# A change to a kernel

A Trainium2 kernel in raw Bass. Each change is traced through the code before it is run; then its result is given, and at the end why.

## The inputs

From the reference program:

~~~python
D_MODEL = 1024
BATCH = 1
SEQ = 512
DEPTH = 1
HEAD_DIM = 64
RWKV_HEADS = 16
RWKV_DIM = RWKV_HEADS * HEAD_DIM
DECAY_LORA = 64
AAA_LORA = 64
GATE_LORA = 160
GN_EPS = HEAD_DIM * 1e-5
RWKV_IN = 3 * RWKV_DIM + DECAY_LORA + AAA_LORA + GATE_LORA
DIL_GROUPS = ((128, 1), (512, 4), (2048, 16))
HEADS_PER_GROUP = 4
ATTN_HEADS = 3 * HEADS_PER_GROUP
ATTN_DIM = ATTN_HEADS * HEAD_DIM
ATTN_OUT_DIM = HEADS_PER_GROUP * HEAD_DIM
IN_SPLITS = (RWKV_DIM, RWKV_DIM, RWKV_DIM, DECAY_LORA, AAA_LORA, GATE_LORA,
             ATTN_DIM, ATTN_DIM, ATTN_DIM, D_MODEL, D_MODEL)
N_IN = RWKV_IN + 3 * ATTN_DIM + 2 * D_MODEL
MEM_LEN = 256
XATTN_HEADS = 4
XATTN_HEAD_DIM = D_MODEL // XATTN_HEADS
FFN_DIM = 4 * D_MODEL
NORM_EPS = 1e-6
DEPTH_2 = 2
F_WIDTH = D_MODEL
F_GROUP_DIM = 128
F_GROUPS = F_WIDTH // F_GROUP_DIM
RET_HEADS = 4
RET_DK = D_MODEL // RET_HEADS
RET_DV = D_MODEL // RET_HEADS
RET_QK = RET_HEADS * RET_DK
RET_V = RET_HEADS * RET_DV
CHUNK = 128
N_MOD = 6
def setup_inputs(seed=0):
    out = dict(first_inputs(seed))
    for name, value in second_inputs(seed + 1).items():
        if name != "x":
            out[name + "_2"] = value
    return out
def setup_inputs(seed=0):
    import zlib
    import numpy as np
    out = dict(_drawn_inputs(seed))
    spreads = {}
    factors = {'norm_mix_g': 3.945,
     'w2': 3.452,
     'a0': 4.133,
     'k_k': 5.35,
     'k_a': 3.173,
     'gn_w': 8.0,
     'gn_b': 8.0,
     'norm_x_g': 8.0,
     'norm_mem_g': 8.0,
     'norm_ffn_g': 3.089,
     'norm1_g_2': 7.319,
     'norm2_g_2': 6.045,
     'conv_b_2': 6.457,
     'final_g_2': 2.843}
    for name, (base, spread) in spreads.items():
        noise = np.random.default_rng([zlib.crc32(name.encode()), seed]).standard_normal(out[name].shape)
        drawn = base * np.exp(spread * noise) if base else spread * noise
        out[name] = __import__('jax').numpy.asarray(drawn.astype(out[name].dtype))
    for name, factor in factors.items():
        out[name] = (out[name] * factor).astype(out[name].dtype)
    return out
~~~

## The kernel

This version passes the check below. Parts that the changes do not touch are left out, as marked.

~~~python
from contextlib import ExitStack
import numpy as np
import concourse.bass as bass
from concourse import mybir
P = 128
F32 = mybir.dt.float32
F32R = mybir.dt.float32r
ALU = mybir.AluOpType
ACT = mybir.ActivationFunctionType
AX_X = mybir.AxisListType.X
D = 1024
S = 512
M = 256
KT = D // P
TC = S // P
# ... lines 16 to 19 left out
XH = 4
# ... lines 21 to 25 left out
BANKS = 4
# ... lines 27 to 49 left out
class Plan:
    def __init__(self):
        self.tiles, self.stages, self.source, self.conv, self.splits = [], {}, [], [], {}
# ... lines 53 to 55 left out
    def plain(self, name, weight, layer, col, n, row=0, k=KT, src="A1"):
        start, per = len(self.tiles), UNIT // P
        for j in range(n):
            blocks = []
            for i in range(k):
                b = j * k + i
                if b % per == 0:
                    self.unit("blocks", weight, layer, row, col, k, b, min(per, n * k - b))
                blocks.append((len(self.source) - 1, P * (b % per), i))
            self.tiles.append(dict(blocks=blocks, src=src, rows=False))
        self.stages[name] = (start, len(self.tiles))
    def pairs(self, name, one, other, n):
        start = len(self.tiles)
        for j in range(n):
            for weight, layer, col, src in (one, other):
                u = self.unit("blocks", weight, layer, 0, col + P * j, KT, 0, KT)
                self.tiles.append(dict(blocks=[(u, P * i, i) for i in range(KT)], src=src, rows=False))
        self.stages[name] = (start, len(self.tiles))
    def token_major(self, name, weight, layer, col, cols, token_tiles, src="A1"):
        start = len(self.tiles)
        for c0 in range(0, cols, 512):
            w = min(512, cols - c0)
            per = UNIT // w
            us = [self.unit("rows", weight, layer, per * P * q, col + c0, w, per) for q in range(KT // per)]
            for t in range(token_tiles):
                self.tiles.append(dict(blocks=[(us[i // per], w * (i % per), i) for i in range(KT)], src=src,
                                       rows=True, width=w, token=t, col=c0))
        self.stages[name] = (start, len(self.tiles))
    def beside_attention(self, first, last):
        for t in range(self.stages[first][0], self.stages[last][1]):
            self.tiles[t]["bank"] = BANKS - 1
    def place(self):
        on, uses, nxt = {}, [0] * BANKS, 0
        for t, T in enumerate(self.tiles):
            b = T.setdefault("bank", nxt)
            nxt = (b + 1) % BANKS
            uses[b] += 1
            T["use"], T["previous"] = uses[b], on.get(b)
            on[b] = t
            T["on"] = dict(on)
    def split(self, name, buf, n, free_after, but=0):
        self.splits[name] = (len(self.conv), len(self.conv) + n)
        for j in range(n):
            self.conv.append((buf, j, self.stages[free_after][1] - but if free_after else 0))
def make_plan():
    p = Plan()
    p.split("n_mix", "A1", 8, None)
# ... lines 103 to 105 left out
    p.split("y_attn", "YA", 2, None)
# ... lines 107 to 110 left out
    p.split("y_rwkv", "A2", 8, None)
# ... lines 112 to 115 left out
    p.split("merged", "A1", 8, "gate_r")
    p.plain("mix_out", "w_out", 0, 0, 8)
    p.split("n_mem", "A2", 8, "rwkv_out")
    p.plain("mem_k", "xa_wkv", 0, 0, 8, src="A2")
    p.token_major("mem_v", "xa_wkv", 0, 1024, 1024, 2, src="A2")
    p.split("n_x", "A1", 8, "mix_out")
# ... lines 122 to 127 stand in the diff
        p.plain(f"up{c}", "ffn_w1", 0, P * a, n)
        p.split(f"hidden{c}", "A2", n, before)
        p.plain(f"down{c}", "ffn_w2", 0, 0, 8, row=P * a, k=n, src="A2")
        before = f"down{c}"
    for l in range(LAYERS):
        p.split(f"n1_{l}", "A1", 8, "up3" if l == 0 else "ff_in0_2")
        p.plain(f"fourier_in{l}", "w_in_2", l, 0, 8)
        p.split(f"fourier{l}", "A2", 8, before)
        p.pairs(f"fourier_out{l}", ("w_in_2", l, 5120, "A1"), ("w_fourier_2", l, 0, "A2"), 8)
        for h in range(XH):
# ... lines 138 to 141 left out
        p.split(f"ret{l}", "A2", 8, f"fourier_out{l}")
        p.pairs(f"ret_out{l}", ("w_in_2", l, 6144, "A1"), ("w_ret_2", l, 0, "A2"), 8)
        p.split(f"m{l}", "A1", 8, f"ret_out{l}", 1)
        p.plain(f"out{l}", "w_out_2", l, 0, 8)
        p.split(f"n2_{l}", "A1", 8, f"out{l}")
        before = f"ret_out{l}"
        for c, (a, n) in enumerate(chunks_of(FF2)):
            p.pairs(f"ff_in{l}_{c}", ("ffn_up_2", l, P * a, "A1"), ("ffn_up_2", l, P * (FF2 + a), "A1"), n)
            p.split(f"ff{l}_{c}", "A2", n, before)
# ... lines 151 to 156 left out
def build_program(nc, plan, ap, out):
    tiles, stages, conv, splits = plan.tiles, plan.stages, plan.conv, plan.splits
    n_units = len(plan.source)
    last_block = {}
    for t, T in enumerate(tiles):
        for i, (u, _, _) in enumerate(T["blocks"]):
            last_block[u] = (t, i)
    UNIT_FREE, within = {}, 0
    for u in sorted(last_block):
        t, i = last_block[u]
        if i == len(tiles[t]["blocks"]) - 1:
# ... lines 168 to 172 left out
    with ctx:
# ... lines 174 to 176 left out
        def sem(name):
            if name not in sems:
                sems[name] = ctx.enter_context(nc.semaphore(name))
            return sems[name]
# ... lines 181 to 196 left out
        banks = [ctx.enter_context(nc.psum_tensor(f"bank{i}", [P, 512], F32)) for i in range(8)]
        free_at = [0]
        def take(*shape):
            n = 1
            for x in shape:
                n *= x
            a = arena[:, free_at[0]:free_at[0] + n]
            free_at[0] += n
            assert free_at[0] <= ARENA, (free_at[0], ARENA)
            if len(shape) == 2:
                return a.rearrange("p (a b) -> p a b", b=shape[1])
            if len(shape) == 3:
                return a.rearrange("p (a b c) -> p a b c", b=shape[1], c=shape[2])
            return a
# ... lines 211 to 251 left out
        PT = take(1280)
# ... lines 253 to 256 left out
        YB = take(KT, S)
# ... lines 258 to 261 left out
        XQ = YB
        XP = take(TC, M)
        XPT = take(2, S)
        x_stat = take(TC, 4)
# ... lines 266 to 309 left out
            return tiles[t]["bank"]
        def evacuated(eng, t):
            eng.wait_ge(sem(f"bank_free{bank_of(t)}"), tiles[t]["use"])
        def all_evacuated(eng, stage):
            for t in tiles[stages[stage][1] - 1]["on"].values():
# ... lines 315 to 318 left out
        NOW = list(range(stages["qk1"][0], stages["v1"][1])), list(range(stages["lora"][0], stages["rkv0"][1]))
# ... lines 320 to 323 left out
        def slot_tiles(it, part):
            ts = NOW[0] + NOW[1]
# ... lines 326 to 329 left out
                for i, (u, _, _) in enumerate(tiles[t]["blocks"]):
# ... lines 331 to 392 left out
        for l in range(LAYERS):
            if l:
                REQUESTS += [(stages[f"ff_out{l - 1}_{len(chunks_of(FF2)) - 1}"][1] - 1, TC)]
            for hd in range(XH):
                before = f"ret_k{l}_{hd + 1}" if hd + 1 < XH else f"ret_g{l}_{hd}"
                REQUESTS += [(stages[before][1] - 1, TC)]
            REQUESTS += [(stages[f"out{l}"][1] - 1, TC)]
        REQUESTS += [(len(tiles) - 1, TC)]
        @block.sync
        def _(sp):
            first_up = min(u for u, _, _ in tiles[stages["up0"][0]]["blocks"])
# ... lines 404 to 419 left out
        def _(pool):
            done = [0]
            def low_weights(end):
                for u in range(done[0], min(end, n_units)):
# ... lines 424 to 427 left out
                    for c in range(0, UNIT, UNIT // 4):
                        cols = slice(c, c + UNIT // 4)
                        ins = nc.gpsimd.tensor_tensor(w_lo[:, k, cols], w_raw[:, k, cols], w_hi[:, k, cols].bitcast(F32),
                                                      ALU.subtract)
                    ins.then_inc(sem("w_low"), 1)
                done[0] = max(done[0], min(end, n_units))
            nc.gpsimd.memset(exponent[:], -0.5).then_inc(sem("exponent_set"), 1)
            pool.wait_ge(sem("exponent_set"), 1)
            for r, (t, cols) in enumerate(REQUESTS):
                low_weights(max(u for u, _, _ in tiles[t]["blocks"]) + 1 + AHEAD if t is not None else AHEAD)
                pool.wait_ge(sem("stats_ready"), r + 1)
                if r >= 2:
                    pool.wait_ge(sem("spread"), r - 1)
# ... lines 441 to 444 left out
        def _(pe):
            seen = {"low": 0, "weights": 0}
            def tile(t, first_conv, n=S, only=None):
                T = tiles[t]
                if T["previous"] is not None and not only:
                    evacuated(pe, T["previous"])
                src = acts[T["src"]]
                dst = banks[bank_of(t)]
                for i, (u, col, k) in enumerate(T["blocks"]):
                    if only is not None and i != only:
                        continue
                    if u + 1 > seen["weights"]:
                        pe.wait_ge(sem("w_low"), u + 1)
                        seen["weights"] = u + 1
                    if first_conv + k + 1 > seen["low"]:
                        pe.wait_ge(sem("low_done"), first_conv + k + 1)
                        seen["low"] = first_conv + k + 1
                    s = u % RING
                    first, last = i == 0, i == len(T["blocks"]) - 1
                    if T["rows"]:
                        w = T["width"]
                        xs = [src[:, q, k, T["token"] * P:(T["token"] + 1) * P] for q in range(2)]
                        wh, wl = w_hi[:, s, col:col + w], w_lo[:, s, col:col + w]
                        o = dst[:, 0:w]
                        nc.tensor.matmul(o, xs[0], wh, start=first, stop=False)
                        nc.tensor.matmul(o, xs[0], wl, start=False, stop=False)
                        mm = nc.tensor.matmul(o, xs[1], wh, start=False, stop=last)
                    else:
                        wh, wl = w_hi[:, s, col:col + P], w_lo[:, s, col:col + P]
                        xh, xl = src[:, 0, k, 0:n], src[:, 1, k, 0:n]
                        o = dst[:, 0:n]
                        nc.tensor.matmul(o, wh, xh, start=first, stop=False)
                        nc.tensor.matmul(o, wh, xl, start=False, stop=False)
                        mm = nc.tensor.matmul(o, wl, xh, start=False, stop=last)
                    if last_block[u] == (t, i) and not last:
                        mm.then_inc(sem("unit_used"), 1)
                if last:
                    mm.then_inc(sem("tile_done"), 1)
# ... lines 483 to 492 left out
            def sum_last(name, n=S):
                s = squares_before(name) + KT - 1
                pe.wait_ge(sem("sq_used"), s)
                pe.wait_ge(sem("stats_ready"), requests[0])
                for c in range(n // P):
                    cols = slice(c * P, (c + 1) * P)
                    nc.tensor.matmul(banks[5][:, c:c + 1], square_sum[:, cols], ones[:, 0:1], start=(c == 0), stop=False,
                                     skip_group_check=True)
                pe.wait_ge(sem("sq_ready"), s + 1)
                for c in range(n // P):
                    cols = slice(c * P, (c + 1) * P)
                    mm = nc.tensor.matmul(banks[5][:, c:c + 1], squares[:, s % 2, cols], ones[:, 0:1], start=False,
                                          stop=True, skip_group_check=True)
                mm.then_inc(sem("sq_used"), 1)
            def spread(bank, n=S, per=1, first=0, again=False):
                requests[0] += not again
                r = requests[0] - 1
                pe.wait_ge(sem("inverse_ready"), r + 1)
                for c in range(n // P):
                    for i in range(per):
                        w = P // per
                        at = first + per * c + i
                        mm = nc.tensor.matmul(bank[w * i:w * (i + 1), c * P:(c + 1) * P],
# ... lines 516 to 525 stand in the diff
                    tile(t, splits[split][0], n)
                if norm:
                    sum_last(norm)
                    spread(banks[4])
            def pair_stage(name, one, other, done=0):
                t0, t1 = stages[name]
                for t in range(t0 + done, t1):
                    tile(t, splits[(one, other)[(t - t0) % 2]][0])
            pe.wait_ge(sem("ld_table"), 16)
            for j in range(KT):
# ... lines 536 to 542 stand in the diff
            def scores(it):
                hh, c = it // TC, it % TC
                if it >= 1:
                    pe.wait_ge(sem("att_scored"), it)
                else:
                    pe.wait_ge(sem("low_done"), splits["n_mix"][1])
                if c == 0 and hh % 2 == 0:
                    for t in range(*stages[f"qk{hh // 2}"]):
                        evacuated(pe, t)
# ... lines 552 to 560 left out
            def turn(it):
# ... lines 562 to 564 left out
                for n, _ in enumerate(att_blocks(it)):
# ... lines 566 to 568 left out
            def weigh(it):
# ... lines 570 to 577 left out
                for n, (g, kc) in enumerate(bl):
# ... lines 579 to 582 left out
            for it in range(4 * TC + 1):
# ... lines 584 to 586 left out
                if it == 1:
                    all_evacuated(pe, "v0")
# ... lines 589 to 611 left out
            def side(name, p):
# ... lines 613 to 632 left out
                elif name in ("kb", "vb"):
                    spread(b, per=2)
# ... lines 635 to 643 left out
            n_mix = splits["n_mix"][0]
            tile(t0, n_mix)
# ... lines 646 to 648 left out
            tile(t0 + 1, n_mix)
            side("ks", 0)
            side("kb", 0)
            tile(t0 + 2, n_mix)
            side("bo", 0)
            for p in range(PAIRS):
                piece = [0]
                def pieces(n):
                    for _ in range(n):
                        if piece[0] < KT * len(beside(p)):
                            tile(beside(p)[piece[0] // KT], n_mix, only=piece[0] % KT)
# ... lines 660 to 769 left out
            t0, t1 = stages["attn_out"]
# ... lines 771 to 778 left out
            for t in range(t0 + 4, t1):
                tile(t, splits["y_attn"][0])
            stage("gate_r", "n_mix")
            stage("rwkv_out", "y_rwkv")
            for i, t in enumerate(range(*stages["mix_out"])):
                tile(t, splits["merged"][0])
                if i == 4:
                    sum_last("mem", M)
                    spread(banks[4], M)
            for t in range(*stages["mem_k"]):
# ... lines 789 to 820 stand in the diff
                for d in range(2):
                    for m in range(2):
# ... lines 823 to 829 stand in the diff
                    k = i % ADA
                    mm = nc.tensor.matmul(banks[6][:, i:i + 1], ADA_SUM[:, k * P:(k + 1) * P], ones[:, 0:1],
                                          start=True, stop=True)
                mm.then_inc(sem("ada_summed"), 1)
            for c, _ in enumerate(chunks_of(FF1)):
                for name, split in ((f"up{c}", "n_ffn"), (f"down{c}", f"hidden{c}")):
                    opened = 0
                    if name == "up0":
                        opened = 3
                        opening(name, split, opened)
                    for t in range(*stages[name]):
                        if t >= stages[name][0] + opened:
                            tile(t, splits[split][0])
                        i = t - stages["up0"][0] - 2
# ... lines 844 to 846 left out
            sum_last("final")
# ... lines 848 to 858 left out
            spread(banks[4], first=TC)
            spread(banks[7], again=True)
            for l in range(LAYERS):
# ... lines 862 to 909 left out
                for hd in range(XH):
                    n = XH * l + hd
# ... lines 912 to 920 left out
                    if hd + 1 < XH:
# ... lines 922 to 931 left out
                    if hd + 1 < XH:
# ... lines 933 to 937 left out
                    if hd + 1 < XH:
# ... lines 939 to 945 left out
                    if hd + 1 < XH:
# ... lines 947 to 949 left out
                    spread(banks[6])
                pair_stage(f"ret_out{l}", f"n1_{l}", f"ret{l}", 1)
                stage(f"out{l}", f"m{l}", norm=f"n2_{l}")
                for c, _ in enumerate(chunks_of(FF2)):
                    stage(f"ff_in{l}_{c}", f"n2_{l}", opened=0 if c else 3)
                    last = c == len(chunks_of(FF2)) - 1
                    after = "out" if l == LAYERS - 1 else f"n1_{l + 1}"
                    stage(f"ff_out{l}_{c}", f"ff{l}_{c}", norm=after if last else None)
        @block.scalar
        def _(act):
            ahead = [0]
            counts = {}
            def done(ins, signal, wait=False):
                counts[signal] = counts.get(signal, 0) + 1
                ins.then_inc(sem(signal), 1)
                if wait:
                    act.wait_ge(sem(signal), counts[signal])
            def follow(t):
                T = tiles[t]
                again = T["rows"] and tiles[t + 1]["blocks"][0][0] == T["blocks"][0][0]
                last = min(max(u for u, _, _ in T["blocks"]) + (0 if again else 2), n_units - 1)
                if t == len(tiles) - 1:
                    last = n_units - 1
                cast_to(last)
            def cast_to(last):
                while ahead[0] <= last:
                    u, k = ahead[0], ahead[0] % RING
                    act.wait_ge(sem(f"w_landed{k}"), 16 * (u // RING + 1))
                    if u >= RING:
                        unit_free(act, u - RING)
# ... lines 980 to 986 stand in the diff
                    sem(f"bank_free{bank_of(t)}"), 1)
            def high(q, shift=None, src=None):
                buf, j, free_after = conv[q]
                act.wait_ge(sem("tmp_ready"), q + 1)
                if free_after:
                    tile_done(act, free_after - 1)
                n = M if splits["n_mem"][0] <= q < splits["n_mem"][1] else S
# ... lines 994 to 999 stand in the diff
                for j, q in enumerate(range(*splits[split])):
                    high(q, None if shifts is None else shifts[:, j:j + 1])
            def square(name, j, src, n=S):
                s = squares_before(name) + j
                if s >= 2:
                    act.wait_ge(sem("sq_used"), s - 1)
# ... lines 1006 to 1014 left out
            cast_opening("qk0", 3)
            highs("n_mix")
            def take_operand(t):
                half = int(t >= stages["qk1"][0])
                j, T = t - stages[f"qk{half}"][0], tiles[t]
                if T["rows"]:
# ... lines 1021 to 1029 stand in the diff
            def to_raw(t, i):
                if i >= 2:
                    act.wait_ge(sem("shift_done"), i - 1)
                take_tile(t, RAW[:, i % 2, 8:8 + S])
            def take_slot(it, part):
                for t in slot_tiles(it, part):
                    if t < stages["lora"][0]:
                        take_operand(t)
                    else:
                        to_raw(t, t - stages["lora"][0])
                if slot_pieces(it, part):
                    cast_to(slot_units(it, part))
            q_attn = splits["y_attn"][0]
            def turned_out(it):
# ... lines 1044 to 1048 left out
                for i in range((nb + 3) // 4):
                    w = min(4, nb - 4 * i) * P
                    ins = nc.scalar.copy(PT[:, 512 * i:512 * i + w], banks[i][:, 0:w])
                done(ins, "att_turned")
            for it in range(4 * TC):
# ... lines 1054 to 1059 left out
                done(nc.scalar.activation(SC[:, it % 2, 0:nb * P], SC[:, it % 2, 0:nb * P], ACT.Exp,
                                          bias=att_stat[:, it % 2, 0:1], scale=1.0,
                                          accum_out=att_stat[:, it % 2, 1:2]), "att_exp")
                take_slot(it, 1)
                if it == 2 * TC + 2:
                    high(q_attn)
            follow(stages["rkv1"][0])
            act.wait_ge(sem("shift_done"), 3)
            done(nc.scalar.activation(LORA[0:64, :], LORA[0:64, :], ACT.Tanh), "lora_ready")
            turned_out(4 * TC - 1)
            for i in range(2):
                done(nc.scalar.activation(GD[:, i, :], GD[:, i, :], ACT.Sigmoid), "lora_ready")
            def raw(p, i):
                to_raw(stages[f"rkv{p}"][0] + i, 3 + 3 * p + i)
            def half_tanh(name, p, dst, bias):
                side_made(act, name, p)
                nc.scalar.activation(dst, banks[4][:], ACT.Tanh, bias=half_bias[:, bias + p:bias + p + 1],
                                     scale=0.5).then_inc(sem("side_emptied"), 1)
            def key_squares(p):
                act.wait_ge(sem("rw_kk"), p + 1)
                done(nc.scalar.activation(RK, KK, ACT.Square), "rw_kk_sq")
            def decays(p):
                act.wait_ge(sem("rw_cs"), p + 1)
                nc.scalar.activation(W, CS, ACT.Exp, scale=LOG_DECAY)
                nc.scalar.activation(WI, CS, ACT.Exp, scale=-LOG_DECAY)
                done(nc.scalar.activation(WX, WX, ACT.Exp, scale=LOG_DECAY), "rw_w")
# ... lines 1086 to 1091 left out
            def spread_a(p):
                act.wait_ge(sem("rw_a"), p + 1)
                for h in range(2):
                    r = slice(64 * h, 64 * h + 64)
                    ins = nc.scalar.copy(AXs[p % 2][r, :, 64 * h:64 * h + 64], ARs[p % 2][r, :, 0, :])
                done(ins, "rw_ax")
            half_tanh("zw", 0, SW, 0)
            half_tanh("za", 0, A_, 8)
            high(q_attn + 1)
            key_squares(0)
            follow(stages["rkv1"][0] + 1)
# ... lines 1103 to 1105 left out
            follow(stages["rkv1"][0] + 2)
            for p in range(PAIRS):
                BX, KX, VX = BXs[p % 2], KXs[p % 2], VXs[p % 2]
                more = p + 1 < PAIRS
                if not more:
                    for j, t in enumerate(beside(p - 1)):
                        take_tile(t, GATES[:, j, :], func=ACT.Sigmoid)
# ... lines 1113 to 1115 left out
                def halves(name, h, wide, compact):
# ... lines 1117 to 1119 left out
                    if wide is not None:
                        ins = nc.scalar.activation(wide[:, cs, :], src, ACT.Copy)
                    if compact is not None:
                        for i in range(2):
                            r = slice(64 * i, 64 * i + 64)
                            ins = nc.scalar.activation(compact[r, cs, :], src[r, :, 64 * i:64 * i + 64], ACT.Copy)
                    ins.then_inc(sem("rw_emptied_a"), 1)
# ... lines 1127 to 1130 left out
                if p:
                    act.wait_ge(sem("rw_yc"), p)
                    done(nc.scalar.activation(YSQ, YC, ACT.Square), "rw_ysq")
# ... lines 1134 to 1136 left out
                for l in range(1, 6):
# ... lines 1138 to 1151 left out
                    if l == 2:
# ... lines 1153 to 1155 left out
                        follow(nxt.pop(0))
                    elif l in (3, 4) and nxt:
                        follow(nxt.pop(0))
# ... lines 1159 to 1171 left out
                while nxt:
                    follow(nxt.pop(0))
                made(act, "Y", p)
                nc.scalar.activation(YK, rbank("Y", p)[:], ACT.Copy).then_inc(sem("rw_emptied_a"), 1)
            for j, t in enumerate(beside(PAIRS - 1)):
                take_tile(t, GATES[:, 4 + j, :], func=ACT.Sigmoid)
# ... lines 1178 to 1182 left out
            done(nc.scalar.activation(YSQ, YC, ACT.Square), "rw_ysq")
            for t in range(*stages["attn_out"]):
                follow(t)
            q = splits["y_rwkv"][0]
            for j, t in enumerate(range(*stages["gate_r"])):
                evacuated(act, stages["attn_out"][0] + j)
                take_tile(t, GATES[:, j, :], func=ACT.Sigmoid)
                high(q + j)
            act.dma_start(H, ap["x"]).then_inc(sem("ld_x"), 16)
            def gates(t_gates):
                for t in t_gates:
# ... lines 1194 to 1196 left out
                    follow(t)
# ... lines 1198 to 1201 left out
                    follow(t + 1)
            q = splits["merged"][0]
            for j, t in enumerate(range(*stages["rwkv_out"])):
                follow(t)
                if j:
                    high(q + j - 1)
            high(q + KT - 1)
            act.wait_ge(sem("ld_mem"), 16)
            q = splits["n_mem"][0]
            for i, t in enumerate(range(*stages["mix_out"])):
                follow(t)
                for j in range(2 * (i % 4), 2 * (i % 4) + 2):
                    if i < 4:
                        square("mem", j, MEM[:, j, :], M)
                    else:
                        high(q + j)
            for j, t in enumerate(range(*stages["mem_k"])):
                evacuated(act, stages["mix_out"][0] + j)
# ... lines 1220 to 1249 stand in the diff
            act.wait_ge(sem("ld_params"), 16)
            done(nc.scalar.activation(c_act, prm("c", 0, 8), ACT.Silu), "c_ready")
            for t in range(*stages["x_out"]):
# ... lines 1253 to 1260 stand in the diff
                for t in range(t0, t1):
                    i = 8 * c + t - t0
                    follow(t)
                    tile_done(act, t)
                    if t - t0 >= 2:
                        act.wait_ge(sem("tmp_ready"), q + t - t0 - 1)
                    nc.scalar.activation(RELU[:, i % 2, :], banks[bank_of(t)][:], ACT.Relu).then_inc(
                        sem(f"bank_free{bank_of(t)}"), 1)
                    if t > t0:
                        high(q + t - t0 - 1)
                high(q + t1 - t0 - 1)
                t0, t1 = stages[f"down{c}"]
                for t in range(t0, t1):
                    follow(t)
                    if c == 3:
                        evacuated(act, t)
# ... lines 1277 to 1280 left out
                        nc.scalar.activation(scaled_squares[:, j % 2, :], H[:, j, :], ACT.Square,
                                             scale=prm("g_final", j)).then_inc(sem("scaled_sq_ready"), 1)
            for l in range(LAYERS):
# ... lines 1284 to 1286 left out
                for j in range(KT + 2):
                    if j < KT:
                        if KT * l + j >= 2:
                            act.wait_ge(sem("f_folded"), KT * l + j - 1)
                        take_tile(t0 + j, UF[:, j % 2, :])
                    if 1 <= j <= KT:
# ... lines 1293 to 1296 left out
                        for i in range(2):
                            done(nc.scalar.copy(PF[:, (j - 1) % 2, 2 * i:2 * i + 2, :],
                                                banks[4 + i][:].rearrange("p (c f) -> p c f", f=256)), "f_half")
                    if j >= 2:
                        high(splits[f"fourier{l}"][0] + j - 2)
                gates(range(stages[f"fourier_out{l}"][0], stages[f"fourier_out{l}"][1], 2))
                def take_values(hd):
                    if XH * l + hd:
# ... lines 1305 to 1310 stand in the diff
                    for what in "qk":
                        for t in range(*stages[f"ret_{what}{l}_{hd}"]):
                            follow(t)
                    if hd == 0:
                        act.wait_ge(sem("gate_used"), counts["gate_ready"])
                        act.dma_start(COS, ap["rotary"][:, 0, :]).then_inc(sem("ret_tables"), 16)
# ... lines 1317 to 1322 left out
                    for t in range(*stages[f"ret_g{l}_{hd}"]):
# ... lines 1324 to 1326 left out
                        take_tile(t, RG[:, i, :], func=ACT.Silu)
                    if hd + 1 < XH:
                        for t in range(*stages[f"ret_q{l}_{hd + 1}"]):
                            follow(t)
                    for d in range(2):
                        act.wait_ge(sem("ret_y"), 2 * n + d + 1)
                        done(nc.scalar.copy(RY[:, d, :], banks[6 + d][:]), "ret_copied")
                    if hd + 1 < XH:
                        for t in range(*stages[f"ret_k{l}_{hd + 1}"]):
                            follow(t)
                    for d in range(2):
                        act.wait_ge(sem("ret_centred"), 2 * n + d + 1)
                        done(nc.scalar.activation(ROT[:, 2 + d, :], RY[:, d, :], ACT.Square), "ret_sq")
                    if hd + 1 < XH:
                        take_values(hd + 1)
                    else:
                        follow(stages[f"ret_out{l}"][0])
                    for d in range(2):
                        high(splits[f"ret{l}"][0] + 2 * hd + d)
                gates(range(stages[f"ret_out{l}"][0], stages[f"ret_out{l}"][1], 2))
                for j in range(KT):
                    high(splits[f"m{l}"][0] + j, src=MERGED[:, j, :])
                t0 = stages[f"out{l}"][0]
                for t in range(*stages[f"out{l}"]):
# ... lines 1351 to 1358 stand in the diff
                    for j in range(n):
                        i = FF2 * l + a + j
                        for half in range(2):
                            if 2 * i + half >= 2:
                                act.wait_ge(sem("conv_done"), 2 * i + half - 1)
                            take_tile(t0 + 2 * j + half, FRAW[:, half, 8:8 + S])
                        act.wait_ge(sem("conv_done"), 2 * i + 1)
                        done(nc.scalar.activation(CONV[:, i % 2, 0, :], CONV[:, i % 2, 0, :], ACT.Gelu), "gelu")
                        if j:
                            high(q + j - 1)
                    high(q + n - 1)
                    t0 = stages[f"ff_out{l}_{c}"][0]
                    for t in range(t0, t0 + 8):
                        follow(t)
                        if c == len(chunks_of(FF2)) - 1:
                            evacuated(act, t)
                            square("out" if l == LAYERS - 1 else f"n1_{l + 1}", t - t0, H[:, t - t0, :])
        @block.vector
        def _(dve):
            counts = {}
            V_ = nc.vector
            def do(ins, signal="vector_step", value=None):
                if value is None:
                    value = counts[signal] = counts.get(signal, 0) + 1
                ins.then_inc(sem(signal), 1)
                dve.wait_ge(sem(signal), value)
            def take_tile(t, make_op):
                tile_done(dve, t)
                do(make_op(banks[bank_of(t)]), f"bank_free{bank_of(t)}", tiles[t]["use"])
            def low(q, shift=None, src=None):
                buf, j, _ = conv[q]
                n = M if splits["n_mem"][0] <= q < splits["n_mem"][1] else S
# ... lines 1391 to 1397 left out
            def split_all(split, make_op, shifts=None):
                q0, q1 = splits[split]
# ... lines 1400 to 1404 left out
            def statistic(src, count, cols, eps):
                r = counts.get("stats_ready", 0)
                if r >= 2:
                    dve.wait_ge(sem("spread"), r - 1)
                if eps is None:
                    do(V_.tensor_scalar(rsqrt(r)[:, 0:cols], src, count, None, ALU.max), "stats_ready")
                else:
                    do(V_.tensor_scalar(rsqrt(r)[:, 0:cols], src, 1.0 / count, eps, ALU.mult, ALU.add), "stats_ready")
            def spread_out():
                dve.wait_ge(sem("spread"), counts["stats_ready"])
# ... lines 1415 to 1426 left out
            def add_to_h(t, j, scale=None):
                if scale is None:
                    take_tile(t, lambda b: V_.tensor_tensor(H[:, j, :], H[:, j, :], b[:], ALU.add))
                else:
                    take_tile(t, lambda b: V_.scalar_tensor_tensor(H[:, j, :], b[:], scale, H[:, j, :], ALU.mult,
# ... lines 1432 to 1436 left out
            split_all("n_mix", lambda j, d: scaled_by(d, H[:, j, :], prm("g_mix", j), "tmp_ready"))
# ... lines 1438 to 1441 left out
            def shift(t, i, mu, dst):
                evacuated(dve, t)
# ... lines 1444 to 1458 left out
            def weights(it):
# ... lines 1460 to 1462 left out
                do(V_.reciprocal(st[:, 2:3], st[:, 1:2]))
# ... lines 1464 to 1515 left out
            def key_statistic(p):
                side_made(dve, "ks", p)
                r = counts.get("stats_ready", 0)
                if r >= 2:
                    dve.wait_ge(sem("spread"), r - 1)
# ... lines 1521 to 1578 left out
            for p in range(PAIRS):
# ... lines 1580 to 1651 left out
                def expand(dst, src, h, signal="vector_step"):
# ... lines 1653 to 1674 left out
            def attention_out(j0, j1):
                for j in range(j0, j1):
                    evacuated(dve, stages["gate_a"][0] + j)
                    take_tile(t_attn + j, lambda b: V_.tensor_tensor(MERGED[:, j, :], GATES[:, j, :], b[:], ALU.mult))
# ... lines 1679 to 1695 left out
            def gated_pairs(name, first, j0=0, j1=KT):
                t0 = stages[name][0]
                for j in range(j0, j1):
                    g = gate()
                    evacuated(dve, t0 + 2 * j)
                    dst = MERGED[:, j, :] if first else g
                    take_tile(t0 + 2 * j + 1, lambda b: V_.tensor_tensor(dst, g, b[:], ALU.mult))
# ... lines 1703 to 1708 left out
            for j, t in enumerate(range(*stages["rwkv_out"])):
                evacuated(dve, stages["gate_r"][0] + j)
                take_tile(t, lambda b: V_.tensor_tensor(GATES[:, j, :], GATES[:, j, :], b[:], ALU.mult))
# ... lines 1712 to 1716 left out
            for i in range(KT):
                if i == 4:
                    inverse_deviation("mem", M)
                for j in (range(2 * (i - 4), 2 * (i - 4) + 2) if i >= 4 else ()):
                    q = splits["n_mem"][0] + j
                    scaled_by(tmp[:, q % 2, 0:M], MEM[:, j, :], prm("g_mem", j), "tmp_ready", M)
                    if j % 2:
                        low(q - 1)
                        low(q)
                add_to_h(stages["mix_out"][0] + i, i)
                for j in (range(2 * i, 2 * i + 2) if i < 4 else ()):
                    add_squares("mem", j, M)
            for j in range(KT - 1):
                add_squares("x", j)
# ... lines 1731 to 1743 stand in the diff
                for d in range(2):
                    q = splits["x_o"][0] + 2 * hd + d
                    do(V_.tensor_copy(tmp[:, q % 2, :], banks[6 + d][:]), "tmp_ready")
                for d in range(2):
                    low(splits["x_o"][0] + 2 * hd + d)
            for j in range(KT):
                add_squares("ffn", j - 1)
                add_to_h(stages["x_out"][0] + j, j)
            do(V_.memset(spare, 0.0), "x_done")
            inverse_deviation("ffn")
# ... lines 1754 to 1766 left out
            for c, _ in enumerate(chunks_of(FF1)):
                t0 = stages[f"up{c}"][0]
                def squared(j, d):
                    evacuated(dve, t0 + j)
# ... lines 1771 to 1774 left out
                for j in range(KT):
# ... lines 1776 to 1784 left out
                    if 16 * c + 8 + j == ADA_SPAN + 3:
                        dve.wait_ge(sem("ada_summed"), 2 * ADA // KT)
                        for l in range(LAYERS):
                            do(V_.tensor_tensor(mods[:, ADA * l:ADA * (l + 1)], banks[6][:, ADA * l:ADA * (l + 1)],
                                                prm(f"ada_b{l}", 0, ADA), ALU.add))
                            for i in range(2):
                                do(V_.scalar_tensor_tensor(scaled[:, 16 * l + 8 * i:16 * l + 8 * i + 8],
                                                           mods[:, ADA * l + 24 * i + 8:ADA * l + 24 * i + 16], 1.0,
                                                           prm(f"norm{i + 1}_{l}", 0, 8), ALU.add, ALU.mult))
# ... lines 1794 to 1796 left out
            dve.wait_ge(sem("spread"), r - 1)
            one, two = rsqrt(r)[:, 0:TC], rsqrt(r)[:, TC:2 * TC]
            do(V_.tensor_scalar(one, banks[5][:, 0:TC], 1.0 / D, EPS, ALU.mult, ALU.add))
            do(V_.reciprocal(two, one))
# ... lines 1801 to 1805 left out
            for l in range(LAYERS):
# ... lines 1807 to 1825 left out
                def fold(j):
                    g = KT * l + j
                    evacuated(dve, stages[f"fourier_in{l}"][0] + j)
# ... lines 1829 to 1850 left out
                def rotate(hd, what, dst):
# ... lines 1852 to 1857 left out
                    take_tile(t0, lambda b: V_.tensor_tensor(ROT[:, 0, :], b[:], SIN, ALU.mult))
                    take_tile(t0 + 1, lambda b: V_.tensor_tensor(ROT[:, 1, :], b[:], COS, ALU.mult))
# ... lines 1860 to 2035 left out
~~~

## The check

Each version is built for the chip and then run in the instruction-level simulator with its race detector on. The run must end, and the outputs must be finite and agree with the reference within bounds. A version can fail by a data race, a semaphore race, a deadlock, NaN or inf, wrong values, a read of memory that it has not written, or a refusal by the build. The simulator fills memory that was never written with NaN and refuses most reads of bytes that still belong to an earlier tile.

## Change 1, to the kernel above

~~~diff
--- before.py
+++ after.py
@@ -122,6 +122,8 @@
     p.plain("x_q", "xa_wq", 0, 0, 8)
     p.split("x_o", "A2", 8, "mem_v")
     p.plain("x_out", "xa_wo", 0, 0, 8, src="A2")
+    for j, t in enumerate(range(p.stages["x_q"][0], p.stages["x_out"][0] + 1)):
+        p.tiles[t]["bank"] = 2 + j % 2
     p.split("n_ffn", "A1", 8, "x_q")
     before = "x_out"
     for c, (a, n) in enumerate(chunks_of(FF1)):
@@ -516,10 +518,12 @@
                                               rsqrt(r)[:, at:at + 1].to_broadcast([P, w]), ident,
                                               start=True, stop=True)
                 mm.then_inc(sem("spread_again" if again else "spread"), 1)
+            def together(ts, split):
+                for k in range(KT):
+                    for t in ts:
+                        tile(t, splits[split][0], only=k)
             def opening(name, split, count):
-                for k in range(KT):
-                    for t in range(stages[name][0], stages[name][0] + count):
-                        tile(t, splits[split][0], only=k)
+                together(range(stages[name][0], stages[name][0] + count), split)
             def stage(name, split, n=S, norm=None, opened=0):
                 opening(name, split, opened)
                 for t in range(stages[name][0] + opened, stages[name][1]):
@@ -536,7 +540,7 @@
                 sum_squares("mix", j)
             spread(banks[4])
             stage("qk0", "n_mix", opened=3)
-            stage("v0", "n_mix")
+            together(range(*stages["v0"]), "n_mix")
             def slot(it, part):
                 for n in slot_pieces(it, part):
                     tile((NOW[0] + NOW[1])[n // KT], splits["n_mix"][0], only=n % KT)
@@ -789,32 +793,42 @@
                 tile(t, splits["n_mem"][0], M)
             sum_last("x")
             spread(banks[4])
-            stage("mem_v", "n_mem")
-            def x_queries(hd):
-                for d in range(2):
-                    tile(stages["x_q"][0] + 2 * hd + d, splits["n_x"][0])
+            for t in range(*stages["mem_v"], 2):
+                together((t, t + 1), "n_mem")
+            def x_query(j):
+                tile(stages["x_q"][0] + j, splits["n_x"][0])
+            x_out = stages["x_out"][0]
+            def x_out_blocks(j, blocks):
+                for k in blocks:
+                    tile(x_out + j, splits["x_o"][0], only=k)
             opening("x_q", "n_x", 2)
             for hd in range(XH):
-                evacuated(pe, stages["x_q"][0] + 2 * hd + 1)
+                for d in range(2):
+                    evacuated(pe, stages["x_q"][0] + 2 * hd + d)
                 if hd == 0:
                     all_evacuated(pe, "mem_v")
                 else:
-                    pe.wait_ge(sem("x_scored"), hd)
+                    pe.wait_ge(sem("x_scored"), TC * hd)
                 for c in range(TC):
                     for k in range(2):
                         mm = nc.tensor.matmul(banks[4 + c // 2][:, M * (c % 2):M * (c % 2 + 1)],
                                               XQ[:, 2 * hd + k, c * P:(c + 1) * P], KM[:, 2 * hd + k, :],
                                               start=(k == 0), stop=(k == 1))
-                mm.then_inc(sem("x_raw"), 1)
+                    if c % 2:
+                        mm.then_inc(sem("x_raw"), 1)
                 if hd + 1 < XH:
-                    x_queries(hd + 1)
-                    for t in tiles[stages["x_q"][0] + 2 * hd + 3]["on"].values():
-                        evacuated(pe, t)
+                    x_query(2 * hd + 2)
+                else:
+                    x_out_blocks(0, range(6))
                 pe.wait_ge(sem("x_p"), hd + 1)
                 for m in range(2):
                     for c in range(TC):
                         mm = nc.tensor.transpose(banks[m][:, c * P:(c + 1) * P], XP[:, c, m * P:(m + 1) * P], ident)
                 mm.then_inc(sem("x_t"), 1)
+                if hd + 1 < XH:
+                    x_query(2 * hd + 3)
+                else:
+                    x_out_blocks(1, range(6))
                 pe.wait_ge(sem("x_turned"), hd + 1)
                 if hd:
                     pe.wait_ge(sem("tmp_ready"), splits["x_o"][0] + 2 * hd)
@@ -823,7 +837,13 @@
                         mm = nc.tensor.matmul(banks[6 + d][:], VM[:, m, 256 * hd + P * d:256 * hd + P * (d + 1)],
                                               XPT[:, m, :], start=(m == 0), stop=(m == 1))
                 mm.then_inc(sem("x_y"), 1)
-            stage("x_out", "x_o", norm="ffn")
+            x_out_blocks(2, range(6))
+            for j in range(3):
+                x_out_blocks(j, range(6, KT))
+            for t in range(x_out + 3, stages["x_out"][1]):
+                tile(t, splits["x_o"][0])
+            sum_last("ffn")
+            spread(banks[4])
             def modulation(b):
                 pe.wait_ge(sem("ada_used"), KT * (b + 1))
                 for i in range(KT * b, KT * (b + 1)):
@@ -980,7 +1000,7 @@
                     nc.scalar.copy(w_hi[:, k, :], w_raw[:, k, :]).then_inc(sem("w_high"), 1)
                     ahead[0] += 1
             def take_tile(t, dst, n=S, func=ACT.Copy, scale=1.0, b0=0):
-                if t not in NOW[0] and t not in NOW[1]:
+                if t not in NOW[0] and t not in NOW[1] and not tiles[t]["rows"]:
                     follow(t)
                 tile_done(act, t)
                 nc.scalar.activation(dst, banks[bank_of(t)][:, 0:n], func, scale=scale).then_inc(
@@ -994,6 +1014,11 @@
                 o, x = acts[buf][:, 0, j, 0:n], tmp[:, q % 2, 0:n] if src is None else src
                 ins = nc.scalar.copy(o, x) if shift is None else nc.scalar.activation(o, x, ACT.Identity, bias=shift)
                 ins.then_inc(sem("high_done"), 1)
+            def take_together(ts, take, ahead):
+                us = sorted({u for t in ts for u, _, _ in tiles[t]["blocks"]})
+                cast_to(us[-1] + ahead)
+                for t in ts:
+                    take(t)
             def cast_opening(name, count):
                 cast_to(max(u for t in range(stages[name][0], stages[name][0] + count) for u, _, _ in tiles[t]["blocks"]))
             def highs(split, shifts=None):
@@ -1021,9 +1046,10 @@
                     take_tile(t, VT[:, T["token"], 384 * half:384 * half + 384], 384)
                 else:
                     take_tile(t, QK[:, 6 * half + j, :], scale=0.125 if j < 3 else 1.0)
-            for t in range(stages["qk0"][0], stages["v0"][1]):
+            cast_opening("qk0", 5)
+            for t in range(*stages["qk0"]):
                 take_operand(t)
-            cast_to(tiles[NOW[0][0]]["blocks"][0][0] + 2)
+            take_together(range(*stages["v0"]), take_operand, 3)
             act.wait_ge(sem("rw_zeroed"), 1)
             act.dma_start(LW_DA, ap["lora_w"][0, :, 0, :]).then_inc(sem("lw_landed"), 16)
             act.dma_start(LW_G, ap["lora_w"][0, :, 1:3, :]).then_inc(sem("lw_g_landed"), 16)
@@ -1220,30 +1246,38 @@
                 square("x", j, H[:, j, :])
                 take_tile(t, KM[:, j, :], M)
             q = splits["n_x"][0]
-            for i, t in enumerate(range(*stages["mem_v"])):
+            def take_memory(t):
                 T = tiles[t]
-                follow(t)
-                high(q + 2 * i)
-                high(q + 2 * i + 1)
                 take_tile(t, VM[:, T["token"], T["col"]:T["col"] + T["width"]], T["width"])
-            def x_queries(hd):
-                for j in range(2 * hd, 2 * hd + 2):
-                    take_tile(stages["x_q"][0] + j, XQ[:, j, :], scale=1.0 / 16)
-            x_queries(0)
+            t0, t1 = stages["mem_v"]
+            cast_to(tiles[t0]["blocks"][-1][0])
+            for j in range(KT // 2):
+                high(q + j)
+            take_together((t0, t0 + 1), take_memory, 3)
+            for j in range(KT // 2, KT):
+                high(q + j)
+            take_together((t0 + 2, t0 + 3), take_memory, 3)
+            def x_query(j):
+                take_tile(stages["x_q"][0] + j, XQ[:, j, :], scale=1.0 / 16)
+            x_query(0)
+            x_query(1)
             for hd in range(XH):
-                act.wait_ge(sem("x_max"), hd + 1)
                 for c in range(TC):
-                    ins = nc.scalar.activation(XP[:, c, :], banks[4 + c // 2][:, M * (c % 2):M * (c % 2 + 1)], ACT.Exp,
-                                               bias=x_stat[:, c, 0:1], scale=1.0, accum_out=x_stat[:, c, 1:2])
-                done(ins, "x_scored")
+                    act.wait_ge(sem("x_max"), TC * hd + c + 1)
+                    done(nc.scalar.activation(XP[:, c, :], banks[4 + c // 2][:, M * (c % 2):M * (c % 2 + 1)], ACT.Exp,
+                                              bias=x_stat[:, c, 0:1], scale=1.0, accum_out=x_stat[:, c, 1:2]), "x_scored")
                 if hd + 1 < XH:
-                    x_queries(hd + 1)
+                    x_query(2 * hd + 2)
+                else:
+                    cast_opening("x_out", 4)
                 act.wait_ge(sem("x_t"), hd + 1)
                 if hd:
                     act.wait_ge(sem("x_y"), hd)
                 for m in range(2):
                     ins = nc.scalar.copy(XPT[:, m, :], banks[m][:])
                 done(ins, "x_turned")
+                if hd + 1 < XH:
+                    x_query(2 * hd + 3)
                 for d in range(2):
                     high(splits["x_o"][0] + 2 * hd + d)
             t0 = stages["x_out"][0]
@@ -1253,8 +1287,9 @@
                 follow(t)
                 evacuated(act, t)
                 square("ffn", t - t0, H[:, t - t0, :])
-            cast_opening("up0", 3)
+            cast_opening("up0", 4)
             highs("n_ffn")
+            cast_opening("up0", 5)
             for c, _ in enumerate(chunks_of(FF1)):
                 q = splits[f"hidden{c}"][0]
                 t0, t1 = stages[f"up{c}"]
@@ -1305,6 +1340,7 @@
                         act.wait_ge(sem("ret_y"), 2 * (XH * l + hd))
                     t0 = stages[f"ret_v{l}_{hd}"][0]
                     for t in range(t0, t0 + TC):
+                        follow(t)
                         take_tile(t, RV[:, t - t0, :], 256)
                 for hd in range(XH):
                     n = XH * l + hd
@@ -1351,8 +1387,9 @@
                     follow(t)
                     evacuated(act, t)
                     square(f"n2_{l}", t - t0, H[:, t - t0, :])
-                cast_opening(f"ff_in{l}_0", 3)
+                cast_opening(f"ff_in{l}_0", 4)
                 highs(f"n2_{l}", shifts_of(l, 1))
+                cast_opening(f"ff_in{l}_0", 5)
                 for c, (a, n) in enumerate(chunks_of(FF2)):
                     t0 = stages[f"ff_in{l}_{c}"][0]
                     q = splits[f"ff{l}_{c}"][0]
@@ -1731,13 +1768,13 @@
             inverse_deviation("x")
             split_all("n_x", lambda j, d: scaled_by(d, H[:, j, :], prm("g_x", j), "tmp_ready"))
             for hd in range(XH):
-                dve.wait_ge(sem("x_raw"), hd + 1)
                 for c in range(TC):
+                    dve.wait_ge(sem("x_raw"), 2 * hd + c // 2 + 1)
                     do(V_.tensor_reduce(x_stat[:, c, 0:1], banks[4 + c // 2][:, M * (c % 2):M * (c % 2 + 1)], AX_X,
-                                        ALU.max, negate=True), "x_max" if c == TC - 1 else "vector_step")
-                dve.wait_ge(sem("x_scored"), hd + 1)
-                do(V_.reciprocal(x_stat[:, :, 2:3], x_stat[:, :, 1:2]))
+                                        ALU.max, negate=True), "x_max")
                 for c in range(TC):
+                    dve.wait_ge(sem("x_scored"), TC * hd + c + 1)
+                    do(V_.reciprocal(x_stat[:, c, 2:3], x_stat[:, c, 1:2]))
                     do(V_.tensor_scalar(XP[:, c, :], XP[:, c, :], x_stat[:, c, 2:3], None, ALU.mult),
                        "x_p" if c == TC - 1 else "vector_step")
                 dve.wait_ge(sem("x_y"), hd + 1)
~~~

### Trace

1. The hunks in order.
- Plan: x_q tiles 0..7 and x_out tile 0 get banks 2,3,2,3,…,2.
- PE: `together` is new. v0 runs block-major over its tiles, and mem_v in pairs.
- PE cross attention: `x_scored` counts per chunk, `x_raw` twice per head. One x_q tile goes at each of two points. x_out tiles 0, 1, 2 run blocks 0..5 early.
- ACT: `take_tile` skips `follow` for row tiles. `take_together`, more `cast_opening`, the reordered mem_v and n_x highs, exp per chunk, and a `follow` for ret_v are added.
- DVE: max and reciprocal go per chunk on `x_stat`, and `x_max` counts four per head.

2. Banks. x_q j is in bank 2+j%2 and x_out 0 in bank 2. `place` then gives x_out 1 bank 3, x_out 2 bank 0, x_out 3 bank 1, x_out 4 bank 2. The four mem_v tiles take four successive banks. The transposes use banks 0 and 1. Could x_q overwrite memory values? `if T["previous"] is not None and not only` is true at `only=0`, so x_q 0 and 1 wait for the mem_v tiles of banks 2 and 3. For banks 0 and 1, `all_evacuated(pe, "mem_v")` precedes head 0's scores and transposes. Both are covered.

3. Does removing the wait over `["on"].values()` expose banks 0 and 1 at heads 1..3? ACT's last read of them is the XPT copy, signalled by `x_turned`. PE waited for hd+1 before head hd's value matmuls, hence before the next transposes. x_out 2 opens bank 0 after `x_turned` reached 4, and x_out 3 opens bank 1 later still. Closed.

4. Query tiles. At head 0, PE waits on bank_free2 and bank_free3 for x_q 0 and 1, scores, then issues x_q 2 and, after the transposes, x_q 3. At head 2 these are 6 and 7; head 3 issues none. ACT takes 2hd+2 after the exps and 2hd+3 after `x_turned`. XQ is read by PE only after both evacuations. ACT's take of 2hd+3 waits for a PE tile issued before PE's `x_turned` wait, so there is no cycle.

5. Scores. PE for head hd waits `x_scored >= 4*hd`: 0 (all_evacuated), 4, 8, 12. `x_raw` rises at c=1 and c=3, so head 3 gives 7 and 8. DVE waits 2hd+c//2+1: 1,1,2,2 at head 0 and 7,7,8,8 at head 3. PE writes bank 5 while DVE reads bank 4, which are different banks. ACT waits `x_max` 4hd+c+1: 1..4, then 13..16. `do` counts the same. A lone producer raises each count by one.

6. ACT may start chunk 0's exp on bank 4 columns 0:256 when `x_max` is 1, while DVE reduces chunk 1 on bank 4 columns 256:512. Before, all four maxima preceded the first exp. Is it a conflict? The addresses are disjoint and both are reads, so no value depends on the order. The Trainium skill's PSUM page does say that the chip raises a collision even for two reading engines on one bank and quadrant. Nothing orders this pair. Whether the detector counts two reads is not shown. The point stays open; data order itself is intact.

7. XP and x_stat. DVE scales XP[c] after `x_scored` 4hd+c+1. Its reciprocal touches x_stat[:,c,1:3], while ACT writes column 1 of other chunks. ACT rewrites XP only after `x_t` of the earlier head, PE's last reader of it. `x_p` still follows chunk 3. Each DVE step waits on its own semaphore in `do`, so reciprocal to scale is safe.

8. Early x_out. At head 3, x_out 0 blocks 0..5 need `low_done` at x_o+6, the lows of heads 0..2. DVE issues head 2's lows before head 3's work, needing ACT's highs x_o+4 and 5 at the end of its head 2, which need only `x_y` 3. No step waits for PE's head 3. x_out 0 and 1 hold open groups in banks 2 and 3, while transposes and values use 0, 1, 6, 7: no `first_mm` clears them. Blocks 6 and 7 close tiles 0, 1, 2 in order, so `tile_done` keeps tile order. Each group is started at k=0 and stopped at k=7.

9. Unit order. With width 512 and 1024-column units, mem_v has 4 units per pair. In `together` the last tile's block is the last use of a unit, agreeing with `last_block`; `unit_used` comes for three units, `tile_done` for the fourth. v0 at width 384 holds two blocks per unit, the same pattern. v0's four tiles need four banks: PE waits for qk0 tiles ACT has already been told to take.

10. Casts. After mem_v pair one (units U..U+3), ACT casts to U+6 before evacuating. With ring R it waits for U+6-R to be freed. PE can finish the pair without its evacuation, so nothing circles for R of 3 or more. v0 is alike, and its final V+6 equals the removed cast of NOW's first unit plus 2.

11. `cast_opening("x_out", 4)` at head 3 needs x_out 3's slot. With R=4 the slot's former unit is x_q 7's, done at head 2. `cast_opening("up0", 4)` before `highs` needs, with R=4, x_out 7 done, which is so. ff_in is similar. The fifth is cast after the highs and needs opening tile 0 done, which needs only highs and lows. A ring of 3 would block here; RING's line is left out, and the verdict cannot rest on it.

12. Highs for n_x. `cast_to(tiles[t0]["blocks"][-1][0])` equals what `follow` of the first row tile cast before, so Pool's look-ahead before the x statistic is no worse fed. Highs 0..3, then pair one, 4..7, then pair two: DVE's n_x work needs `spread` of x, issued by PE before mem_v, and for its lows ACT's highs, of which 4..7 follow pair one; pair one itself follows only highs 0..3, so nothing circles. A1 was freed by mix_out.

13. Row tiles without `follow`: v0 and mem_v are cast by `take_together`, ret_v by its new `follow`, and v1 is in NOW. Each has its cast.

14. Banks 6 and 7 keep the `tmp_ready` wait. `sum_last("ffn")` uses bank 5 and `spread` bank 4, after `x_p` 4 implies their reads ended.

15. Weighing. No certain fault appears. The riskiest new access is ACT's exp beside DVE's reduction in one bank: step 5's `x_max` wait orders each value, while the same-bank overlap of two reads remains. Second is the ring depth. The forecast is a pass, with a bank conflict as the chief alternative.

Verdict before the run: it passes the check (chance of passing: 69 in 100).

### Result

The version failed with a data race.

~~~text
PsumBankConflict: PSUM bank conflict (core 0): DVE READ(bank4) and the earlier Activation READ(bank4) both use PSUM bank 4, partitions 0-31, and nothing orders them: the earlier instruction is Activation instruction #681 and engine DVE is only synchronized with Activation instructions through #680.
Prior Instruction I-22790 : ACT Activation wait:S[x_max]>=1 out=[dt.float32@arena_set+9216:[[21000, 128], [1, 256]], dt.float32@arena_set+11265:[[21000, 128], [1, 1]]] in=[dt.float32@bank4_set:[[512, 128], [1, 256]], dt.float32@arena_set+11264:[[21000, 128], [1, 1]], 1, 0] func=ActivationFunctionType.Exp  update:S[x_scored]++1
Current Instruction I-27986 : DVE TensorReduce wait:S[x_raw]>=1 out=[dt.float32@arena_set+11268:[[21000, 128], [1, 1]]] in=[dt.float32@bank4_set+256:[[512, 128], [1, 256]]] op=AluOpType.max axis=AxisListType.X negate=True  update:S[x_max]++1
~~~

## Trying a fix

Step 6 found it: ACT's Exp on `bank4_set` waits `x_max` >= 1, while DVE's TensorReduce reads `bank4_set+256`, unordered. Chunks 2 and 3 repeat it in bank 5. Each exp must wait for both maxima of its bank, so its single wait line is the place.

~~~diff
--- before.py
+++ after.py
@@ -1264,5 +1264,5 @@
             for hd in range(XH):
                 for c in range(TC):
-                    act.wait_ge(sem("x_max"), TC * hd + c + 1)
+                    act.wait_ge(sem("x_max"), TC * hd + 2 * (c // 2) + 2)
                     done(nc.scalar.activation(XP[:, c, :], banks[4 + c // 2][:, M * (c % 2):M * (c % 2 + 1)], ACT.Exp,
                                               bias=x_stat[:, c, 0:1], scale=1.0, accum_out=x_stat[:, c, 1:2]), "x_scored")
~~~

The waits become 2, 2, 4, 4 at head 0 and 14, 14, 16, 16 at head 3, all reached by DVE before it waits on `x_scored`, so no cycle arises. Bank 4 may be exponentiated while bank 5 is reduced. PE rewrites the banks only after the exps, which follow the maxima. The residual risk is a later fault that this one hid, mainly the ring depth behind the fourth and fifth openings, since RING is not printed. Chance of passing: 85 in 100.

The patched version passed the check.

The run confirms that ordering each bank's two maxima before its first exp satisfies the check; the patched version was not run on a chip. The patch cures the fault in both banks. It gives up the overlap of an exp with the next maximum inside one bank and keeps DVE on bank 5 beside ACT on bank 4. The feared block from ring depth did not appear. The change's other hunks passed together, none of them tested alone.

## Why change 1 failed

The rule that decides is the one in the Trainium skill's "PSUM — Partial Sum Buffer": any two engines on one bank and quadrant collide, reads against reads included, even on disjoint columns. Before the change, ACT waited for `hd + 1` on a count that DVE raised only at `c == TC - 1`, so all four maxima came first. By that page, a chip run in which the two reads overlap would end with the collision error and could read wrong data.

The trace in hindsight. Step 6 found the exact pair, then left it open: "Whether the detector counts two reads is not shown." Step 15 turned that into a pass. The rule it had just cited includes reads against reads, and the check includes a race detector. Step 6's "so no value depends on the order" is also false for the chip: the same page says that colliding reads mostly return wrong data. Its "data order itself is intact" holds only for the dependencies between the instructions, and says nothing of access to the bank. Step 15's "No certain fault appears" is false: the unordered pair of step 6 is the fault. The removal of the earlier protection was visible in the diff.

Step 5's "which are different banks" covers PE against DVE only. Step 15's "`x_max` wait orders each value" is true but not the question: bank access must be ordered too.

The second concern, ring depth, is unchanged in the patched version, which passed.

To carry over. When a wait on a whole group of PSUM reads or writes is split per chunk, check which chunks share a bank: two engines need ordering per bank and quadrant, even for two reads of disjoint columns.
